# Transformer layer with indexed top-k attention, gated feed-forward, per-layer embedding gate

A Trainium2 kernel in Tile, and a series of changes to it. Each change is traced through the code, then its result is given.

The kernel runs one layer over 256 rows, held as two row tiles of 128. Weights arrive as 53 packed chunks; for each, ScalarE copies `raw` into an F32R tile `hi` and VectorE subtracts `hi` from `raw` to give `lo`, so that matmuls accumulate three products in PSUM. Most chunks rotate through three slots for each of the `wp` tags `raw`, `hi` and `lo`, and a few borrow idle slots of other pools. TensorE runs in the order in which the code issues its work, with attention steps placed between projection matmuls by `tick`; the other engines are ordered by tracked dependencies and slot releases, except that a last `manual_schedule` block also names ScalarE and VectorE. Hidden FFN blocks are transposed through VectorE and DRAM against a permuted `w_down`, and the end normalises and stores both row tiles.

## The inputs

The reference program's inputs, by name, type and shape:

~~~text
x: float32 [1, 256, 1024]
p: float32 [1, 1, 256, 256]
g_attn: float32 [1, 1024]
w_in: float32 [1, 1024, 2500]
g_idx_k: float32 [1, 64]
w_out: float32 [1, 1024, 1024]
g_ffn: float32 [1, 1024]
w_gate: float32 [1, 1024, 2816]
w_up: float32 [1, 1024, 2816]
w_down: float32 [1, 2816, 1024]
g_ple: float32 [1, 1024]
w_ple_gate: float32 [1, 1024, 1024]
w_ple_proj: float32 [1, 256, 1024]
g_final: float32 [1024]
~~~

## The kernel

This version passes the check below.

~~~python
from contextlib import ExitStack
import concourse.bass as bass
import concourse.tile as tile
from concourse import mybir
from concourse.masks import make_identity
from concourse._compat import with_exitstack
F32 = mybir.dt.float32
F32R = mybir.dt.float32r
BF16 = mybir.dt.bfloat16
I32 = mybir.dt.int32
AF = mybir.ActivationFunctionType
ALU = mybir.AluOpType
AX = mybir.AxisListType
P = 128
D = 1024
KD = D // P
NT = 2
DFF = 2816
KF = DFF // P
NQ = 512
EPS = 1e-6
BIG = 1e30
NEG = -3.0e38
SENT = -3.3e38
TOPK = 64
LOOK = 3
WARM = 33
NS = 2
W0 = 452
AW = 1 + 256 + W0
URG = 100
IN_GROUPS = [(512, 964), (964, 1476), (1476, 1988), (1988, 2500), (0, 512)]
FF_BLOCKS = [(b * NQ, min(NQ, DFF - b * NQ)) for b in range((DFF + NQ - 1) // NQ)]
def _chunks():
    out = []
    order = [(1, k, 1) for k in range(NS)] + [(1, k, 2) for k in range(NS, KD, 2)]
    order += [(g, k, 4) for g in range(2, 5) for k in (0, 4)]
    out += [(f"g{g}", k, nk, IN_GROUPS[g][1] - IN_GROUPS[g][0], "w_in", IN_GROUPS[g][0]) for g, k, nk in order]
    out.append(("pp", 0, 2, D, "w_ple_proj", 0))
    out += [("wo", k0, 2, D, "w_out", 0) for k0 in (4, 6, 0, 2)]
    for b, (f0, fw) in enumerate(FF_BLOCKS):
        if 2 * fw > NQ:
            out += [(f"f{b}_{j}", k0, 4, fw, w, f0) for j, w in enumerate(("w_gate", "w_up")) for k0 in (0, 4)]
        else:
            out += [(f"f{b}_0", k0, 4, 2 * fw, ("w_gate", "w_up"), f0) for k0 in (0, 4)]
    out += [("wd", k0, 2, D, "w_down", 0) for k0 in range(0, KF, 2)]
    out += [(f"pg{c}", k0, 4, NQ, "w_ple_gate", c * NQ) for c in range(2) for k0 in (0, 4)]
    return out
CHUNKS = _chunks()
@with_exitstack
def layer_kernel(
    ctx: ExitStack,
    tc: tile.TileContext,
    xa: bass.AP,
    x: bass.AP,
    pT: bass.AP,
    w: bass.AP,
    g_k: bass.AP,
    g_ffn: bass.AP,
    g_ple: bass.AP,
    g_fin: bass.AP,
    cs: bass.AP,
    out: bass.AP,
):
    nc = tc.nc
    ctx.enter_context(tc.manual_schedule(engines={mybir.EngineType.PE}))
    cst = ctx.enter_context(tc.tile_pool(name="cst", bufs=1))
    wp = ctx.enter_context(tc.tile_pool(name="wp", bufs=3))
    act = ctx.enter_context(tc.tile_pool(name="act", bufs=1))
    sm = ctx.enter_context(tc.tile_pool(name="sm", bufs=2))
    ps_acc = ctx.enter_context(tc.tile_pool(name="ps_acc", bufs=4, space=bass.MemoryType.PSUM))
    ps_aux = ctx.enter_context(tc.tile_pool(name="ps_aux", bufs=4, space=bass.MemoryType.PSUM))
    def acc(name):
        return ps_acc.tile([P, NQ], F32, tag="acc", name=name)
    def aux(name):
        return ps_aux.tile([P, NQ], F32, tag="aux", name=name)
    chunks, off = [], 0
    for kind, k0, nk, width, _, _ in CHUNKS:
        n = P * nk * width
        chunks.append((kind, k0, w[off : off + n].rearrange("(p n) -> p n", p=P), nk, width))
        off += n
    index = {(c[0], c[1]): i for i, c in enumerate(chunks)}
    ready = {}
    state = {"hi": 0, "lo": 0}
    tiles = {}
    def load(upto):
        while state["hi"] <= min(upto, len(chunks) - 1):
            i = state["hi"]
            kind, k0, src, nk, cw = chunks[i]
            n = nk * cw
            if nk == 1:
                raw = a2.tile([P, n], F32, tag="pr", name=f"raw{i}", bufs=4)
            elif kind == "g1":
                if k0 < 6:
                    if k0 == 2:
                        state["g1"] = act.tile([P, 2048], F32, tag="yH", name="raw_g1")
                    raw = state["g1"][:, (k0 - 2) // 2 * n : (k0 // 2) * n]
                else:
                    raw = act.tile([P, n], F32, tag="yL", name=f"raw{i}")
            else:
                raw = wp.tile([P, 2048], F32, tag="raw", name=f"raw{i}")
            nc.sync.dma_start(raw[:, :n], src)
            if i == len(chunks) - 1:
                hi = state["ff"].tile([P, 2048], F32R, tag="hidH", name=f"hi{i}", bufs=1)
            elif nk == 1:
                hi = a2.tile([P, n], F32R, tag="rt2", name=f"hi{i}")
            elif kind == "g1":
                hi = at.tile([P, n], F32R, tag={2: "qbT", 4: "kbT", 6: "vb"}[k0], name=f"hi{i}")
            else:
                hi = wp.tile([P, 2048], F32R, tag="hi", name=f"hi{i}")
            step = cw * max(1, min(nk, 1024 // cw))
            for o in range(0, n, step):
                nc.scalar.copy(hi[:, o : o + step], raw[:, o : o + step])
            tiles[i] = (raw, hi)
            state["hi"] += 1
    def split(upto):
        load(upto)
        while state["lo"] <= min(upto, len(chunks) - 1):
            i = state["lo"]
            kind, k0, src, nk, cw = chunks[i]
            n = nk * cw
            raw, hi = tiles.pop(i)
            if i == len(chunks) - 1:
                lo = state["ff"].tile([P, 2048], F32R, tag="hidL", name=f"lo{i}", bufs=1)
            elif nk == 1:
                lo = a2.tile([P, n], F32R, tag="r0", name=f"lo{i}")
            elif kind == "g1":
                if k0 < 6:
                    if k0 == 2:
                        state["g1l"] = act.tile([P, 2048], F32R, tag="pp", name="lo_g1")
                    lo = state["g1l"][:, (k0 - 2) // 2 * n : (k0 // 2) * n]
                else:
                    lo = at.tile([P, n], F32R, tag="idxT", name=f"lo{i}")
            else:
                lo = wp.tile([P, 2048], F32R, tag="lo", name=f"lo{i}")
            step = cw * max(1, min(nk, 1024 // cw))
            for o in range(0, n, step):
                e = o + step
                nc.vector.tensor_tensor(
                    lo[:, o:e], raw[:, o:e], hi[:, o:e].bitcast(F32), op=ALU.subtract
                )
            ready[i] = (
                hi[:, :n].rearrange("p (k w) -> p k w", k=nk),
                lo[:, :n].rearrange("p (k w) -> p k w", k=nk),
            )
            state["lo"] += 1
    def need(kind, k0):
        i = index[(kind, k0)]
        load(i + LOOK)
        ahead = (1 if k0 == 0 else 2) if kind in ("g2", "g3", "g4") else 0
        split(i + ahead)
        return ready[i]
    def mm3(ps, aH, aL, wH, wL, start, stop):
        nc.tensor.matmul(ps, aH, wH, start=start, stop=False)
        nc.tensor.matmul(ps, aH, wL, start=False, stop=False)
        nc.tensor.matmul(ps, aL, wH, start=False, stop=stop)
    def urgent():
        return tc.high_priority(offset=URG)
    def tsl(t):
        return slice(t * P, (t + 1) * P)
    def rsqrt(m, n, name):
        y = sm.tile([P, n], F32, tag=f"rs_y{n}", name=f"{name}_y", bufs=6)
        i = sm.tile([P, n], I32, tag=f"rs_i{n}", name=f"{name}_i")
        a = sm.tile([P, n], F32, tag=f"rs_a{n}", name=f"{name}_a")
        h = sm.tile([P, n], F32, tag=f"rs_h{n}", name=f"{name}_h")
        nc.vector.tensor_scalar(i, m.bitcast(I32), 1, None, op0=ALU.arith_shift_right)
        nc.vector.tensor_scalar(y.bitcast(I32), i, -1.0, float(0x5F3759DF), op0=ALU.mult, op1=ALU.add)
        nc.vector.tensor_scalar(h, m, -0.5, None, op0=ALU.mult)
        for _ in range(3):
            if n == 1:
                nc.vector.scalar_tensor_tensor(a, y, h, y, op0=ALU.mult, op1=ALU.mult)
            else:
                nc.vector.tensor_tensor(a, y, y, op=ALU.mult)
                nc.vector.tensor_tensor(a, a, h, op=ALU.mult)
            nc.vector.scalar_tensor_tensor(y, a, 1.5, y, op0=ALU.add, op1=ALU.mult)
        return y
    actx = ExitStack()
    at = actx.enter_context(tc.tile_pool(name="at", bufs=1))
    a2 = actx.enter_context(tc.tile_pool(name="a2", bufs=2))
    wz = wp.tile([P, P], BF16, tag="pTr", name="wz", bufs=1)
    nc.vector.memset(wz, 0.0)
    wps = aux("warm")
    for i in range(WARM):
        nc.tensor.matmul(wps[:, :P], wz, wz, start=i == 0, stop=i == WARM - 1)
    XH = act.tile([P, KD, 256], F32R, tag="XH", name="XH")
    XL = act.tile([P, KD, 256], F32R, tag="XL", name="XL")
    g0 = {}
    pair = {}
    def load_a(k):
        if k < NS:
            raw = a2.tile([P, AW], F32, tag="pT", name=f"a{k}", bufs=2)
            hi = a2.tile([P, W0], F32R, tag="lg", name=f"ahi{k}")
            lo = a2.tile([P, W0], F32R, tag="rel", name=f"alo{k}")
        else:
            if k % 2 == 0:
                pair["raw"] = wp.tile([P, 2048], F32, tag="raw", name=f"a{k}")
                pair["hi"] = wp.tile([P, 2048], F32R, tag="hi", name=f"ahi{k}")
                pair["lo"] = wp.tile([P, 2048], F32R, tag="lo", name=f"alo{k}")
            j = k % 2
            raw = pair["raw"][:, j * AW : (j + 1) * AW]
            hi = pair["hi"][:, j * W0 : (j + 1) * W0]
            lo = pair["lo"][:, j * W0 : (j + 1) * W0]
        nc.sync.dma_start(raw, xa[k * P * AW : (k + 1) * P * AW].rearrange("(p n) -> p n", p=P))
        gain, xk, wk = raw[:, 0:1], raw[:, 1:257], raw[:, 257:AW]
        nc.scalar.activation(XH[:, k, :], xk, AF.Copy, scale=gain)
        if k == 0:
            nc.vector.tensor_copy(hi, wk)
        else:
            nc.scalar.copy(hi, wk)
        nc.vector.scalar_tensor_tensor(
            XL[:, k, :], xk, gain, XH[:, k, :].bitcast(F32), op0=ALU.mult, op1=ALU.subtract
        )
        nc.vector.tensor_tensor(lo, wk, hi.bitcast(F32), op=ALU.subtract)
        g0[k] = (hi, lo)
    for k in range(KD):
        load_a(k)
        if k < NS:
            split(k)
    split(NS + 2)
    load(NS + 3)
    h = act.tile([P, NT, D], F32, tag="h", name="h")
    nc.sync.dma_start(h, x)
    cst_cs = cst.tile([P, NT, P], F32, tag="cs", name="cst_cs")
    nc.sync.dma_start(cst_cs, cs)
    gk = cst.tile([P, 64], F32, tag="gk", name="gk")
    nc.sync.dma_start(gk, g_k.partition_broadcast(P))
    mm = sm.tile([P, 2 * NT], F32, tag="mm", name="mm")
    m_x = mm[:, 0:NT]
    ssx = sm.tile([P, NT], F32, tag="ssx", name="ssx")
    for t in range(NT):
        junk = wp.tile([P, D], BF16, tag="pTr", name=f"junk{t}", bufs=1)
        nc.scalar.activation(junk, h[:, t, :], AF.Square, accum_out=ssx[:, t : t + 1])
    load(NS + 5)
    ident = cst.tile([P, P], F32, tag="ident", name="ident")
    make_identity(nc, ident)
    ones = cst.tile([P, 1], F32, tag="ones", name="ones")
    nc.gpsimd.memset(ones, 1.0)
    with actx:
        cadd = at.tile([P, 256], F32, tag="cadd", name="cadd")
        init = at.tile([P, 256], F32, tag="init", name="init")
        for tl, fill in ((cadd, BIG), (init, NEG)):
            nc.gpsimd.memset(tl, 0.0)
            nc.gpsimd.affine_select(
                out=tl[:, P:256], in_=tl[:, P:256], pattern=[[-1, P]], compare_op=ALU.is_ge,
                fill=fill, base=0, channel_multiplier=1,
            )
        kcs = at.tile([P, NT, P], F32, tag="kcs", name="kcs")
        qcs = at.tile([P, NT, P], F32, tag="qcs", name="qcs")
        yH = act.tile([P, KD, 256], F32R, tag="yH", name="yH")
        yL = act.tile([P, KD, 256], F32R, tag="yL", name="yL")
        idxT = at.tile([P, 4, 256], F32, tag="idxT", name="idxT")
        qbT = at.tile([P, 4, 256], F32, tag="qbT", name="qbT")
        kbT = at.tile([P, 4, 256], F32, tag="kbT", name="kbT")
        r0b = at.tile([P, NT, 8, 64], F32, tag="qaT", name="r0b")
        va = at.tile([P, NT, 64], F32, tag="va", name="va")
        vb = at.tile([P, NT, NQ], F32, tag="vb", name="vb")
        w4 = at.tile([P, NT, 4], F32, tag="w4", name="w4")
        dmask = at.tile([P, NT, 256], F32, tag="dmask", name="dmask")
        plan = {}
        def tick(*key):
            for f in plan.pop(key, ()):
                f()
        def piece(g, pss, k, ts):
            if g == 0:
                (wH, wL), r = g0[k], slice(None)
            else:
                c0 = max(c[1] for c in chunks if c[0] == f"g{g}" and c[1] <= k)
                wH, wL = need(f"g{g}", c0)
                wH, wL = wH[:, k - c0, :], wL[:, k - c0, :]
            width = wH.shape[1]
            for n, (aT, wT) in enumerate(((XH, wH), (XL, wH), (XH, wL)) if len(ts) > 1 and k else ((XH, wH), (XH, wL), (XL, wH))):
                for t in ts:
                    nc.tensor.matmul(
                        pss[t][:, :width], aT[:, k, tsl(t)], wT,
                        start=k == 0 and n == 0, stop=k == KD - 1 and n == 2,
                    )
        def group(g, pss, first=0):
            for i in range(first, KD):
                for k in (i - i % 2, i - i % 2 + 1):
                    piece(g, pss, k, (i % 2,))
                tick(f"g{g}", i)
        def rope(dst, src, tab, nh, name):
            t2 = a2.tile([P, 8, 64], F32, tag="rt2", name=f"{name}_t2")
            nc.vector.tensor_tensor(dst, src, tab[:, 0:64].unsqueeze(1).to_broadcast([P, nh, 64]), op=ALU.mult)
            nc.vector.tensor_tensor(
                t2[:, :nh, 0:32], src[:, :, 32:64], tab[:, 64:96].unsqueeze(1).to_broadcast([P, nh, 32]), op=ALU.mult
            )
            nc.vector.tensor_tensor(
                t2[:, :nh, 32:64], src[:, :, 0:32], tab[:, 96:128].unsqueeze(1).to_broadcast([P, nh, 32]), op=ALU.mult
            )
            nc.vector.tensor_tensor(dst, dst, t2[:, :nh, :], op=ALU.add)
        r0s = {}
        rxk = {}
        def norm_g0(pss):
            mv = sm.tile([P, NT, 2], F32, tag="mv", name="mv", bufs=1)
            for t in range(NT):
                st = sm.tile([P, 6], F32, tag="st", name=f"st{t}")
                nc.vector.bn_stats(st, pss[t][:, 384:448])
                nc.vector.bn_aggr(mv[:, t, :], st)
            nc.vector.tensor_scalar(m_x, ssx, 1.0 / D, EPS, op0=ALU.mult, op1=ALU.add)
            nc.vector.scalar_tensor_tensor(mm[:, NT : 2 * NT], m_x, EPS, mv[:, :, 1], op0=ALU.mult, op1=ALU.add)
            rr = rsqrt(mm, 2 * NT, "rx")
            rx, sk = rr[:, 0:NT], rr[:, NT : 2 * NT]
            rq = sm.tile([P, NT], F32, tag="rq", name="rq", bufs=1)
            nc.vector.tensor_scalar(rq, rx, -0.125, None, op0=ALU.mult)
            rxk["rx"] = rx
            for t in range(NT):
                nc.vector.tensor_scalar(kcs[:, t, :], cst_cs[:, t, :], rx[:, t : t + 1], None, op0=ALU.mult)
            for t in range(NT):
                nc.gpsimd.tensor_scalar(qcs[:, t, :], cst_cs[:, t, :], rq[:, t : t + 1], None, op0=ALU.mult)
            state["sk"] = mv, sk
        def evac_g0(pss):
            rx, (mv, sk) = rxk["rx"], state["sk"]
            for t in range(NT):
                nc.scalar.activation(va[:, t, :], pss[t][:, 64:128], AF.Copy, scale=rx[:, t : t + 1])
                nc.vector.tensor_scalar(
                    w4[:, t, :], pss[t][:, 448:452], rx[:, t : t + 1], 0.0625, op0=ALU.mult, op1=ALU.mult
                )
            for t in range(NT):
                r0 = r0b[:, t, :, :]
                kn = sm.tile([P, 64], F32, tag="kn", name=f"kn{t}")
                nc.vector.tensor_scalar(
                    kn, pss[t][:, 384:448], mv[:, t, 0:1], sk[:, t : t + 1], op0=ALU.subtract, op1=ALU.mult
                )
                nc.vector.tensor_tensor(kn, kn, gk, op=ALU.mult)
                rope(r0[:, 6:8, :], kn.unsqueeze(1).to_broadcast([P, 2, 64]), cst_cs[:, t, :], 2, f"ki{t}")
                rope(r0[:, 0:6, :], pss[t][:, 0:384].rearrange("p (h d) -> p h d", d=64), kcs[:, t, :], 6, f"r0{t}")
                nc.vector.tensor_copy(r0[:, 1, :], r0[:, 0, :])
                r0s[t] = r0
        def transpose4(src, dstT, t, name):
            pt = aux(name)
            for b in range(4):
                nc.tensor.transpose(pt[:, b * P : (b + 1) * P], src[:, b * P : (b + 1) * P], ident)
            with urgent():
                nc.scalar.copy(dstT[:, :, tsl(t)], pt.rearrange("p (b n) -> p b n", b=4))
        def tp_idx(t):
            transpose4(r0s[t].rearrange("p h d -> p (h d)"), idxT, t, f"tidx{t}")
        ropes = {}
        def evac_rope(g, pss, tabs, name):
            for t in range(NT):
                r = a2.tile([P, 8, 64], F32, tag="r0", name=f"{name}{t}")
                rope(r, pss[t].rearrange("p (h d) -> p h d", d=64), tabs[:, t, :], 8, f"{name}{t}")
                ropes[(g, t)] = r
        def tp_rope(g, t, dstT):
            transpose4(ropes[(g, t)].rearrange("p h d -> p (h d)"), dstT, t, f"tr{g}{t}")
        scores = {}
        def qk_idx(t):
            n = (t + 1) * P
            s = scores[t] = a2.tile([P, 256], F32, tag="score", name=f"score{t}")
            off = 256 - n
            rels = []
            for e in range(2):
                ps = aux(f"qki{t}_{e}")
                r = slice(64 * e, 64 * e + 64)
                for i in range(2):
                    nc.tensor.matmul(
                        ps[:, i * n : (i + 1) * n], idxT[r, 1 + i, tsl(t)], idxT[r, 3, 0:n], start=True, stop=True
                    )
                rel = a2.tile([P, NQ], F32, tag="rel", name=f"rel{t}_{e}")
                nc.scalar.activation(rel[:, : 2 * n], ps[:, : 2 * n], AF.Relu)
                rels.append(rel)
            for hd in range(4):
                i = hd // 2
                prev = init[:, off:256] if hd == 0 else s[:, :n]
                nc.vector.scalar_tensor_tensor(
                    s[:, :n], rels[hd % 2][:, i * n : (i + 1) * n], w4[:, t, hd : hd + 1], prev, op0=ALU.mult, op1=ALU.add
                )
        def topk(t):
            n = (t + 1) * P
            off = 256 - n
            s = scores[t]
            m8 = sm.tile([P, 8], F32, tag="m8", name=f"m8_{t}")
            for _ in range(TOPK // 8):
                nc.vector.max(m8, s[:, :n])
                nc.vector.match_replace(s[:, :n], m8, s[:, :n], SENT)
            nc.vector.tensor_scalar(dmask[:, t, :n], s[:, :n], -3.2e38, BIG, op0=ALU.is_gt, op1=ALU.mult)
            nc.vector.tensor_tensor(dmask[:, t, :n], dmask[:, t, :n], cadd[:, off:256], op=ALU.max)
        class Unit:
            def __init__(self, kind, t, h0):
                self.kind, self.t, self.h0 = kind, t, h0
                self.n = (t + 1) * P
                self.nb = NQ // self.n
                self.name = f"{kind}{t}{h0}"
            def qk(self):
                t, n, nb = self.t, self.n, self.nb
                nh = 2 * nb
                pss = [aux(f"qk_{self.name}{e}") for e in range(2)]
                for i in range(nb):
                    for e in range(2):
                        r = slice(64 * e, 64 * e + 64)
                        pair = self.h0 // 2 + i
                        if self.kind == "a":
                            q, k = qaT[r, pair, tsl(t)], idxT[r, 0, 0:n]
                        else:
                            q, k = qbT[r, pair, tsl(t)], kbT[r, pair, 0:n]
                        nc.tensor.matmul(pss[e][:, i * n : (i + 1) * n], q, k, start=True, stop=True)
                mask = dmask[:, t, :n] if self.kind == "a" else cadd[:, 256 - n : 256]
                self.pr = []
                mn = sm.tile([P, 8], F32, tag="mn", name=f"mn_{self.name}", bufs=3)
                su = sm.tile([P, 8], F32, tag="su", name=f"su_{self.name}", bufs=3)
                rc = sm.tile([P, 8], F32, tag="rc", name=f"rc_{self.name}", bufs=3)
                for e in range(2):
                    ps = pss[e]
                    lg = a2.tile([P, NQ], F32, tag="lg", name=f"lg_{self.name}{e}")
                    pr = a2.tile([P, NQ], F32, tag="pr", name=f"pr_{self.name}{e}", bufs=4)
                    for i in range(nb):
                        sl = slice(i * n, (i + 1) * n)
                        j = e * nb + i
                        nc.vector.tensor_tensor_reduce(
                            lg[:, sl], ps[:, sl], mask, 1.0, 3.0e38, ALU.add, ALU.min, mn[:, j : j + 1]
                        )
                    for i in range(nb):
                        sl = slice(i * n, (i + 1) * n)
                        j = e * nb + i
                        nc.scalar.activation(
                            pr[:, sl], lg[:, sl], AF.Exp, bias=mn[:, j : j + 1], scale=-1.0, accum_out=su[:, j : j + 1]
                        )
                    je = slice(e * nb, (e + 1) * nb)
                    nc.vector.reciprocal(rc[:, je], su[:, je])
                    p3 = pr.rearrange("p (i n) -> p i n", i=nb)
                    nc.vector.tensor_tensor(p3, p3, rc[:, je].unsqueeze(2).to_broadcast([P, nb, n]), op=ALU.mult)
                    self.pr.append(pr)
                self.pT = a2.tile([P, 2, NQ], F32, tag="pT", name=f"pT_{self.name}", bufs=2)
            def tp(self, e):
                pt = aux(f"pt_{self.name}{e}")
                for b in range(4):
                    nc.tensor.transpose(pt[:, b * P : (b + 1) * P], self.pr[e][:, b * P : (b + 1) * P], ident)
                with urgent():
                    nc.scalar.copy(self.pT[:, e, :], pt)
            def pv(self):
                t, nb = self.t, self.nb
                ns = t + 1
                pv = aux(f"pv_{self.name}")
                for i in range(nb):
                    for s in range(ns):
                        for e in range(2):
                            hd = self.h0 + 2 * i + e
                            v = va[:, s, :] if self.kind == "a" else vb[:, s, hd * 64 : (hd + 1) * 64]
                            b = i * ns + s
                            nc.tensor.matmul(
                                pv[64 * e : 64 * e + 64, i * P : (i + 1) * P],
                                v, self.pT[:, e, b * P : (b + 1) * P], start=s == 0, stop=s == ns - 1,
                            )
                k0 = (0 if self.kind == "a" else 4) + self.h0 // 2
                src = pv[:, : nb * P].rearrange("p (k n) -> p k n", k=nb)
                with urgent():
                    nc.scalar.copy(yH[:, k0 : k0 + nb, tsl(t)], src)
                    nc.vector.tensor_tensor(
                        yL[:, k0 : k0 + nb, tsl(t)], src, yH[:, k0 : k0 + nb, tsl(t)].bitcast(F32), op=ALU.subtract
                    )
        B = [Unit("b", t, h0) for t, h0 in ((0, 0), (1, 0), (1, 4))]
        A = [Unit("a", t, h0) for t, h0 in ((0, 0), (1, 0), (1, 4))]
        def at_tick(key, *fs):
            plan.setdefault(key, []).extend(fs)
        def tp(u, e):
            return lambda: u.tp(e)
        at_tick(("g3", 2), lambda: tp_rope(1, 0, qbT))
        at_tick(("g3", 3), lambda: tp_rope(1, 1, qbT))
        at_tick(("g3", 4), lambda: tp_idx(0))
        at_tick(("g3", 5), lambda: tp_idx(1))
        at_tick(("g3", 7), lambda: qk_idx(0))
        at_tick(("g4", 0), lambda: qk_idx(1), lambda: tp_rope(2, 0, kbT))
        at_tick(("g4", 1), lambda: tp_rope(2, 1, kbT))
        at_tick(("g4", 2), B[0].qk)
        at_tick(("g4", 3), B[1].qk)
        at_tick(("g4", 5), tp(B[0], 0))
        at_tick(("g4", 6), tp(B[0], 1))
        at_tick(("g4", 6), B[2].qk)
        at_tick(("g4", 7), B[0].pv, lambda: topk(0))
        at_tick(("pp", 0), tp(B[1], 0))
        at_tick(("pp", 0), lambda: topk(1))
        at_tick(("pp", 1), tp(B[1], 1))
        at_tick(("pp", 2), tp(B[2], 0))
        at_tick(("pp", 3), B[1].pv, tp(B[2], 1), lambda: tp_rope(4, 0, qaT))
        at_tick(("wb", 0), A[0].qk, lambda: tp_rope(4, 1, qaT))
        at_tick(("wb", 1), B[2].pv)
        at_tick(("wb", 2), A[1].qk)
        at_tick(("wb", 3), tp(A[0], 0))
        at_tick(("wb", 4), tp(A[0], 1))
        at_tick(("wb", 5), A[0].pv, A[2].qk)
        at_tick(("wb", 6), tp(A[1], 0))
        at_tick(("wb", 7), tp(A[1], 1))
        at_tick(("wa", 0), A[1].pv, tp(A[2], 0))
        at_tick(("wa", 1), tp(A[2], 1))
        at_tick(("wa", 2), A[2].pv)
        p0 = [aux(f"g0_{t}") for t in range(NT)]
        p1 = [acc(f"g1_{t}") for t in range(NT)]
        for k in range(KD):
            piece(0, p0, k, range(NT))
            if k < NS:
                piece(1, p1, k, range(NT))
        split(NS + 3)
        norm_g0(p0)
        split(NS + 4)
        group(1, p1, NS)
        rx = rxk["rx"]
        evac_rope(1, p1, qcs, "qb")
        split(NS + 5)
        evac_g0(p0)
        p2 = [acc(f"g2_{t}") for t in range(NT)]
        group(2, p2)
        evac_rope(2, p2, kcs, "kb")
        p3 = [acc(f"g3_{t}") for t in range(NT)]
        group(3, p3)
        for t in range(NT):
            nc.scalar.activation(vb[:, t, :], p3[t], AF.Copy, scale=rx[:, t : t + 1])
        p4 = [acc(f"g4_{t}") for t in range(NT)]
        qaT = at.tile([P, 4, 256], F32, tag="qaT", name="qaT")
        group(4, p4)
        evac_rope(4, p4, qcs, "qa")
        pp = act.tile([P, NT, D], F32, tag="pp", name="pp")
        pTr = wp.tile([P, 512], F32, tag="pTr", name="pTr", bufs=1)
        pTH = wp.tile([P, 2, 256], F32R, tag="pTH", name="pTH", bufs=1)
        pTL = wp.tile([P, 2, 256], F32R, tag="pTL", name="pTL", bufs=1)
        nc.sync.dma_start(pTr, pT)
        nc.scalar.copy(pTH.rearrange("p k n -> p (k n)"), pTr)
        nc.vector.tensor_tensor(
            pTL.rearrange("p k n -> p (k n)"), pTr, pTH.rearrange("p k n -> p (k n)").bitcast(F32), op=ALU.subtract
        )
        for t in range(NT):
            for c in range(2):
                ps = acc(f"pp{t}{c}")
                wH, wL = need("pp", 0)
                cc = slice(c * NQ, (c + 1) * NQ)
                for k in range(2):
                    mm3(ps, pTH[:, k, tsl(t)], pTL[:, k, tsl(t)], wH[:, k, cc], wL[:, k, cc], k == 0, k == 1)
                nc.scalar.copy(pp[:, t, cc], ps)
                tick("pp", 2 * t + c)
        po = {(t, c): acc(f"wo{t}{c}") for t in range(NT) for c in range(2)}
        def wo_mms(kk, t, c):
            wH, wL = need("wo", kk - kk % 2)
            cc = slice(c * NQ, (c + 1) * NQ)
            mm3(po[(t, c)], yH[:, kk, tsl(t)], yL[:, kk, tsl(t)], wH[:, kk % 2, cc], wL[:, kk % 2, cc], kk == 4, kk == 3)
        for t in range(NT):
            for kk in (4, 5, 6, 7):
                for c in range(2):
                    wo_mms(kk, t, c)
                tick("wb", 4 * t + kk - 4)
        i = 0
        for c in range(2):
            for kk in range(4):
                wo_mms(kk, 0, c)
                if kk % 2:
                    tick("wa", i)
                    i += 1
    gB = {}
    for nm, g in (("ffn", g_ffn), ("ple", g_ple), ("fin", g_fin)):
        gB[nm] = act.tile([P, D], F32, tag="gB", name=f"gB{nm}", bufs=2)
        nc.sync.dma_start(gB[nm], g.partition_broadcast(P))
    dram = ctx.enter_context(tc.tile_pool(name="dram", bufs=3, space=bass.MemoryType.DRAM))
    ff = state["ff"] = ctx.enter_context(tc.tile_pool(name="ff", bufs=2))
    hgs = {}
    def pre(t, c, g, ps):
        cc = slice(c * NQ, (c + 1) * NQ)
        with urgent():
            nc.vector.tensor_tensor(h[:, t, cc], h[:, t, cc], ps, op=ALU.add)
        hg = act.tile([P, NQ], F32, tag="hg", name=f"hg_{g}{t}{c}", bufs=3)
        with urgent():
            nc.vector.tensor_tensor(hg, h[:, t, cc], gB[g][:, cc], op=ALU.mult)
        hgs[(t, c)] = hg
    def trn(t, c, XHn, XLn, name):
        hg = hgs[(t, c)]
        pt = aux(f"ht_{name}{t}{c}")
        for b in range(4):
            nc.tensor.transpose(pt[:, b * P : (b + 1) * P], hg[:, b * P : (b + 1) * P], ident)
        pv = pt.rearrange("p (b n) -> p b n", b=4)
        kk = slice(4 * c, 4 * c + 4)
        with urgent():
            nc.scalar.copy(XHn[:, kk, tsl(t)], pv)
            nc.vector.tensor_tensor(XLn[:, kk, tsl(t)], pv, XHn[:, kk, tsl(t)].bitcast(F32), op=ALU.subtract)
    FH = act.tile([P, KD, 256], F32R, tag="XH", name="FH")
    FL = act.tile([P, KD, 256], F32R, tag="XL", name="FL")
    for c in range(2):
        pre(0, c, "ffn", po[(0, c)])
    for kk in range(4):
        wo_mms(kk, 1, 0)
    trn(0, 0, FH, FL, "f")
    pre(1, 0, "ffn", po[(1, 0)])
    for kk in range(4):
        wo_mms(kk, 1, 1)
        if kk == 1:
            trn(0, 1, FH, FL, "f")
    pre(1, 1, "ffn", po[(1, 1)])
    def rstd_h(t, name):
        s1 = sm.tile([P, 1], F32, tag="ss1", name=f"ss_{name}{t}")
        m1 = sm.tile([P, 1], F32, tag="m1", name=f"m_{name}{t}")
        sqt = ff.tile([P, D], BF16, tag="sg", name=f"sq_{name}{t}", bufs=3)
        nc.scalar.activation(sqt, h[:, t, :], AF.Square, accum_out=s1)
        nc.vector.tensor_scalar(m1, s1, 1.0 / D, EPS, op0=ALU.mult, op1=ALU.add)
        return rsqrt(m1, 1, f"{name}{t}")
    hidH = ff.tile([P, KF, 256], F32R, tag="hidH", name="hidH", bufs=1)
    hidL = ff.tile([P, KF, 256], F32R, tag="hidL", name="hidL", bufs=1)
    rf = {0: rstd_h(0, "f")}
    def hid_out(b, t, hid, w):
        tb = ff.tile([P, NQ], F32, tag="hidB", name=f"hidb{b}{t}", bufs=2)
        nc.vector.transpose(tb[:, :w], hid[:, :w])
        dr = dram.tile([P, NQ], F32, tag="hidD", name=f"hidd{b}{t}")
        nc.sync.dma_start(dr[:, :w], tb[:, :w])
        return b, t, w, dr
    def hid_in(b, t, w, dr):
        ht = ff.tile([P, NQ], F32, tag="hidt", name=f"hidt{b}{t}", bufs=2)
        n = w // 4
        for g in range(4):
            nc.sync.dma_start(
                ht[32 * g : 32 * g + 32, :w].rearrange("p (s n) -> p s n", s=4),
                dr[:, g * n : g * n + n].rearrange("(s j) n -> j s n", s=4),
            )
        return b, t, w, ht
    def hid_split(b, t, w, ht):
        nb = w // P
        pv = ht[:, :w].rearrange("p (s b i) -> p b s i", s=4, b=nb)
        kk = slice(4 * b, 4 * b + nb)
        hH = hidH[:, kk, tsl(t)].rearrange("p b (s i) -> p b s i", s=4)
        nc.scalar.copy(hH, pv)
        nc.vector.tensor_tensor(
            hidL[:, kk, tsl(t)].rearrange("p b (s i) -> p b s i", s=4), pv, hH.bitcast(F32), op=ALU.subtract
        )
    hq = {"out": [], "in": []}
    def hid_step(*new):
        if hq["in"]:
            hid_split(*hq["in"].pop(0))
        if hq["out"]:
            hq["in"].append(hid_in(*hq["out"].pop(0)))
        if new:
            hq["out"].append(hid_out(*new))
    for b, (f0, w) in enumerate(FF_BLOCKS):
        pgu = {}
        both = 2 * w <= NQ
        cw = 2 * w if both else w
        for j in range(1 if both else 2):
            for t in range(NT):
                ps = acc(f"ff{b}{t}{j}")
                for k in range(KD):
                    wH, wL = need(f"f{b}_{j}", k - k % 4)
                    mm3(
                        ps[:, :cw], FH[:, k, tsl(t)], FL[:, k, tsl(t)], wH[:, k % 4, :], wL[:, k % 4, :],
                        k == 0, k == KD - 1,
                    )
                    if (b, j, t) == (0, 0, 0) and k in (4, 7):
                        trn(1, int(k == 7), FH, FL, "f")
                pgu[(j, t)] = ps
                if b == 0 and (j, t) == (0, 0):
                    rf[1] = rstd_h(1, "f")
                if j == 0:
                    sg = ff.tile([P, NQ], F32, tag="sg", name=f"sg{b}{t}", bufs=3)
                    nc.scalar.activation(sg[:, :w], ps[:, :w], AF.Silu, scale=rf[t])
                    pgu[("s", t)] = sg
                if j == 1 or both:
                    up = ps[:, cw - w : cw]
                    hid = ff.tile([P, NQ], F32, tag="hid", name=f"hid{b}{t}", bufs=2)
                    nc.vector.scalar_tensor_tensor(
                        hid[:, :w], up, rf[t], pgu[("s", t)][:, :w], op0=ALU.mult, op1=ALU.mult
                    )
                    hid_step(b, t, hid, w)
    pd = {(t, c): acc(f"wd{t}{c}") for t in range(NT) for c in range(2)}
    TAILK = KF - 4
    def wd_mms(k, t, c):
        wH, wL = need("wd", k - k % 2)
        cc = slice(c * NQ, (c + 1) * NQ)
        mm3(pd[(t, c)], hidH[:, k, tsl(t)], hidL[:, k, tsl(t)], wH[:, k % 2, cc], wL[:, k % 2, cc], k == 0, k == KF - 1)
    for t, c in ((0, 0), (0, 1), (1, 0), (1, 1)):
        for k in range(2):
            wd_mms(k, t, c)
    for k in range(2, TAILK):
        for t in range(NT):
            for c in range(2):
                wd_mms(k, t, c)
        if k in (2, 6):
            hid_step()
    UH = act.tile([P, KD, 256], F32R, tag="XH", name="UH")
    UL = act.tile([P, KD, 256], F32R, tag="XL", name="UL")
    for t in range(NT):
        for c in range(2):
            for k in range(TAILK, KF):
                wd_mms(k, t, c)
                if (t, c, k) == (1, 1, TAILK + 1):
                    trn(0, 1, UH, UL, "u")
            pre(t, c, "ple", pd[(t, c)])
            if (t, c) == (1, 0):
                trn(0, 0, UH, UL, "u")
    ru = {0: rstd_h(0, "u")}
    def ple_mms(t, c, ps, o, w, hook=None):
        for k in range(KD):
            wH, wL = need(f"pg{c}", k - k % 4)
            mm3(
                ps[:, :w], UH[:, k, tsl(t)], UL[:, k, tsl(t)], wH[:, k % 4, o : o + w], wL[:, k % 4, o : o + w],
                k == 0, k == KD - 1,
            )
            if hook:
                hook(k)
    def ple_evac(t, f0, w, ps, prev, mid=None):
        cc = slice(f0, f0 + w)
        sg = ff.tile([P, NQ], F32, tag="sg", name=f"sgp{t}{f0}", bufs=3)
        nc.scalar.activation(sg[:, :w], ps[:, :w], AF.Sigmoid, scale=ru[t])
        nc.vector.tensor_tensor(sg[:, :w], sg[:, :w], pp[:, t, cc], op=ALU.mult)
        nc.vector.tensor_tensor(h[:, t, cc], h[:, t, cc], sg[:, :w], op=ALU.add)
        sqt = ff.tile([P, NQ], F32, tag="hid", name=f"sq_o{t}{f0}", bufs=2)
        s3 = sm.tile([P, 1], F32, tag="s3", name=f"s3{t}{f0}")
        if prev is None and t == 0:
            nc.scalar.activation(sqt[:, :w], h[:, t, cc], AF.Square, accum_out=s3)
        else:
            nc.vector.tensor_tensor_reduce(
                sqt[:, :w], h[:, t, cc], h[:, t, cc], 1.0, 0.0 if prev is None else prev, ALU.mult, ALU.add, s3
            )
        if mid:
            mid()
        if t == 0:
            nc.gpsimd.tensor_tensor(h[:, t, cc], h[:, t, cc], gB["fin"][:, cc], op=ALU.mult)
        else:
            nc.vector.tensor_tensor(h[:, t, cc], h[:, t, cc], gB["fin"][:, cc], op=ALU.mult)
        return s3
    def hook(k):
        if k in (4, 7):
            trn(1, int(k == 7), UH, UL, "u")
    eps = cst.tile([P, 1], F32, tag="eps", name="eps")
    nc.gpsimd.memset(eps, EPS)
    ps = acc("pg00")
    ple_mms(0, 0, ps, 0, NQ, hook)
    ru[1] = rstd_h(1, "u")
    sp = ple_evac(0, 0, NQ, ps, None)
    ps = acc("pg01")
    ple_mms(0, 1, ps, 0, NQ)
    sp = ple_evac(0, NQ, NQ, ps, sp)
    s0 = sp
    ps = acc("pg10")
    ple_mms(1, 0, ps, 0, NQ)
    with tc.manual_schedule(engines={mybir.EngineType.PE, mybir.EngineType.Activation, mybir.EngineType.DVE}):
        m = sm.tile([P, 1], F32, tag="m3", name="m30")
        nc.vector.tensor_scalar(m, s0, 1.0 / D, EPS, op0=ALU.mult, op1=ALU.add)
        r = rsqrt(m, 1, "o0")
        def out0():
            for a in (0, NQ):
                nc.scalar.activation(h[:, 0, a : a + NQ], h[:, 0, a : a + NQ], AF.Copy, scale=r)
                nc.sync.dma_start(out[tsl(0), a : a + NQ], h[:, 0, a : a + NQ])
        sp = ple_evac(1, 0, NQ, ps, None, out0)
        rt = sm.tile([P, 1], F32, tag="m3", name="rt")
        sums = [sp]
        for j in range(2):
            ps = acc(f"pg11{j}")
            ple_mms(1, 1, ps, j * 256, 256)
            sums.append(ple_evac(1, NQ + j * 256, 256, ps, sums[-1]))
        nc.scalar.activation(rt, sums[-1], AF.Sqrt, bias=eps, scale=1.0 / D)
        r = sm.tile([P, 1], F32, tag="m3r", name="r1")
        nc.vector.reciprocal(r, rt)
        cut = 384
        nc.vector.tensor_scalar(h[:, 1, cut:], h[:, 1, cut:], r, None, op0=ALU.mult)
        nc.sync.dma_start(out[tsl(1), cut:], h[:, 1, cut:])
        nc.scalar.activation(h[:, 1, :cut], h[:, 1, :cut], AF.Copy, scale=r)
        nc.scalar.dma_start(out[tsl(1), :cut], h[:, 1, :cut])
_INS = ["xa", "x", "pT", "w", "g_k", "g_ffn", "g_ple", "g_fin", "cs"]
_OUTS = [((256, D), "float32")]
def _tables():
    import numpy as np
    inv = (np.float64(10000.0) ** (-np.arange(32) / 32)).astype(np.float32)
    ang = (np.arange(256, dtype=np.float32)[:, None] * inv[None, :]).astype(np.float64)
    c, s = np.cos(ang).astype(np.float32), np.sin(ang).astype(np.float32)
    tab = np.concatenate([c, c, -s, s], axis=1)
    return np.ascontiguousarray(tab.reshape(2, P, P).transpose(1, 0, 2))
def _pack(inputs):
    import numpy as np
    a = {k: np.asarray(v) for k, v in inputs.items()}
    def rows(w):
        return np.ascontiguousarray(w.reshape(-1, P, w.shape[-1]).transpose(1, 0, 2))
    xT = a["x"][0].T.reshape(KD, P, 256)
    gT = a["g_attn"][0].reshape(KD, P, 1)
    w0 = a["w_in"][0][:, IN_GROUPS[0][0] : IN_GROUPS[0][1]].reshape(KD, P, W0)
    def cols(names, r0, r1, c0, width):
        names = names if isinstance(names, tuple) else (names,)
        n = width // len(names)
        return np.concatenate([a[name][0][r0:r1, c0 : c0 + n] for name in names], axis=1)
    def down(m):
        parts = [m[f0 : f0 + n].reshape(4, n // P, 32, -1).transpose(1, 0, 2, 3).reshape(n, -1) for f0, n in FF_BLOCKS]
        return np.concatenate(parts, axis=0)[None]
    a["w_down"] = down(a["w_down"][0])
    flat = [rows(cols(name, k0 * P, (k0 + nk) * P, c0, width)).ravel() for _, k0, nk, width, name, c0 in CHUNKS]
    return {
        "xa": np.ascontiguousarray(np.concatenate([gT, xT, w0], axis=2)).ravel(),
        "x": rows(a["x"][0]),
        "pT": rows(np.ascontiguousarray(a["p"][0, 0].T)).reshape(P, -1),
        "w": np.concatenate(flat),
        "g_k": a["g_idx_k"][0],
        "g_ffn": a["g_ffn"][0],
        "g_ple": a["g_ple"][0],
        "g_fin": a["g_final"],
        "cs": _tables(),
    }
def kernel(**inputs):
    import numpy as _np
    import concourse.bacc as _bacc
    import concourse.tile as _tile
    from concourse import mybir as _mybir
    from concourse.bass_utils import run_bass_kernel_spmd as _run
    packed = _pack(inputs)
    nc = _bacc.Bacc("TRN2", target_bir_lowering=False, num_devices=1)
    arrays, args = {}, []
    for name in _INS:
        a = _np.ascontiguousarray(packed[name])
        arrays[f"in_{name}_dram"] = a
        args.append(nc.dram_tensor(f"in_{name}_dram", a.shape, _mybir.dt.from_np(a.dtype), kind="ExternalInput").ap())
    for i, (shape, dtype) in enumerate(_OUTS):
        dt = _mybir.dt.from_np(_np.dtype(dtype))
        args.append(nc.dram_tensor(f"out_{i}_dram", shape, dt, kind="ExternalOutput").ap())
    with _tile.TileContext(nc) as tc:
        layer_kernel(tc, *args)
    r = _run(nc, [arrays], core_ids=[0])
    return r.results[0]["out_0_dram"].reshape(1, 256, D)
~~~

## The check

Each version is built for the chip and then run in the instruction-level simulator with its race detector on. The run must end, and the outputs must be finite and agree with the reference within bounds. A version can fail by a data race (a PSUM bank conflict among them), a semaphore race, a deadlock, NaN or inf, wrong values, a read of memory that it has not written, or a refusal by the build. The simulator fills memory that was never written with NaN and refuses most reads of bytes that still belong to an earlier tile. Tile gives a tile its slot at its first write; tiles of one tag take their slots in the order in which the code first writes them, while other ready work may be reordered; a deadlock over slots is found when the kernel is built.

## Change 1, to the kernel above

~~~diff
--- before.py
+++ after.py
@@ -104,8 +104,6 @@
                 hi = state["ff"].tile([P, 2048], F32R, tag="hidH", name=f"hi{i}", bufs=1)
             elif nk == 1:
                 hi = a2.tile([P, n], F32R, tag="rt2", name=f"hi{i}")
-            elif kind == "g1":
-                hi = at.tile([P, n], F32R, tag={2: "qbT", 4: "kbT", 6: "vb"}[k0], name=f"hi{i}")
             else:
                 hi = wp.tile([P, 2048], F32R, tag="hi", name=f"hi{i}")
             step = cw * max(1, min(nk, 1024 // cw))
@@ -124,13 +122,6 @@
                 lo = state["ff"].tile([P, 2048], F32R, tag="hidL", name=f"lo{i}", bufs=1)
             elif nk == 1:
                 lo = a2.tile([P, n], F32R, tag="r0", name=f"lo{i}")
-            elif kind == "g1":
-                if k0 < 6:
-                    if k0 == 2:
-                        state["g1l"] = act.tile([P, 2048], F32R, tag="pp", name="lo_g1")
-                    lo = state["g1l"][:, (k0 - 2) // 2 * n : (k0 // 2) * n]
-                else:
-                    lo = at.tile([P, n], F32R, tag="idxT", name=f"lo{i}")
             else:
                 lo = wp.tile([P, 2048], F32R, tag="lo", name=f"lo{i}")
             step = cw * max(1, min(nk, 1024 // cw))
@@ -147,8 +138,7 @@
     def need(kind, k0):
         i = index[(kind, k0)]
         load(i + LOOK)
-        ahead = (1 if k0 == 0 else 2) if kind in ("g2", "g3", "g4") else 0
-        split(i + ahead)
+        split(i)
         return ready[i]
     def mm3(ps, aH, aL, wH, wL, start, stop):
         nc.tensor.matmul(ps, aH, wH, start=start, stop=False)
~~~

The change gives the two-row g1 chunks hi and lo tiles from the rotating wp tags instead of borrowed at and act slots, and makes need split only the chunk it was asked for. Two things are to be checked: whether the hi and lo slots of wp are freed in an order that PE's matmul sequence can reach, and whether every lo piece is written before its first matmul.

`load_a` writes three pairs into `wp`, for k = 2, 4 and 6, which fill the three slots of `hi` and of `lo`. Behind them the tags now carry chunks 2, 3 and 4 (g1 rows 2 to 7), then 5 and 6 (g2), 7 and 8 (g3). PE keeps program order: `piece(0, p0, k, range(NT))` to k = 7, then `group(1, p1, NS)`, g2, g3, g4. The g0 matmuls for k = 2 and 3 release the first pair to chunk 2; the other pairs serve chunks 3 and 4. Chunk 5 takes chunk 2's slots once `group` has run k = 2 and 3 for both row tiles. Each slot is released by matmuls issued before those of the chunk that takes it.

`need` calls `split(i)` before `return ready[i]`, and `split` assigns `ready[i]` after its subtracts cover all n elements: one step of 1024 for a two-row g1 chunk, two for n = 2048. Chunks 8 to 12 are now split inside their own `need` calls, still ahead of their matmuls, which are tracked reads of `lo`. At i = 8 the load of chunk 11 finds `raw` held by chunks 8 to 10; `split(8)` frees one, since its `lo` slot is chunk 5's, which g2's first four rows release.

Verdict: it passes the check.

Result: the version passed the check.

## Change 2, to the kernel above

~~~diff
--- before.py
+++ after.py
@@ -688,26 +688,22 @@
             )
             if hook:
                 hook(k)
-    def ple_evac(t, f0, w, ps, prev, mid=None):
+    def ple_evac(t, f0, w, ps, prev):
         cc = slice(f0, f0 + w)
         sg = ff.tile([P, NQ], F32, tag="sg", name=f"sgp{t}{f0}", bufs=3)
         nc.scalar.activation(sg[:, :w], ps[:, :w], AF.Sigmoid, scale=ru[t])
         nc.vector.tensor_tensor(sg[:, :w], sg[:, :w], pp[:, t, cc], op=ALU.mult)
         nc.vector.tensor_tensor(h[:, t, cc], h[:, t, cc], sg[:, :w], op=ALU.add)
-        sqt = ff.tile([P, NQ], F32, tag="hid", name=f"sq_o{t}{f0}", bufs=2)
+        sqt = ff.tile([P, NQ], F32, tag="hid", name=f"sq_o{t}{f0}", bufs=3)
         s3 = sm.tile([P, 1], F32, tag="s3", name=f"s3{t}{f0}")
-        if prev is None and t == 0:
+        if prev is None:
             nc.scalar.activation(sqt[:, :w], h[:, t, cc], AF.Square, accum_out=s3)
         else:
             nc.vector.tensor_tensor_reduce(
-                sqt[:, :w], h[:, t, cc], h[:, t, cc], 1.0, 0.0 if prev is None else prev, ALU.mult, ALU.add, s3
+                sqt[:, :w], h[:, t, cc], h[:, t, cc], 1.0, prev, ALU.mult, ALU.add, s3
             )
-        if mid:
-            mid()
-        if t == 0:
+        if not (t == 1 and f0 >= NQ):
             nc.gpsimd.tensor_tensor(h[:, t, cc], h[:, t, cc], gB["fin"][:, cc], op=ALU.mult)
-        else:
-            nc.vector.tensor_tensor(h[:, t, cc], h[:, t, cc], gB["fin"][:, cc], op=ALU.mult)
         return s3
     def hook(k):
         if k in (4, 7):
~~~

The change drops the mid parameter of ple_evac, takes the first sum of squares of both row tiles on ScalarE, gives sqt three buffers, and alters where the gB["fin"] product is issued. Two things are to be checked: whether each column of h is multiplied by gB["fin"] once before its store to out, and whether every call of ple_evac matches its parameter list.

Both calls for t = 0, and the one for t = 1 with f0 = 0, reach the `nc.gpsimd.tensor_tensor` product with `gB["fin"]`. The calls with t = 1 and f0 = 512 and 768 fail `if not (t == 1 and f0 >= NQ):`, and the closing lines scale `h[:, 1, cut:]` by `r` alone. Columns 512 to 1023 of the second row tile go out without the gain.

The signature is now `def ple_evac(t, f0, w, ps, prev):`, while `sp = ple_evac(1, 0, NQ, ps, None, out0)` passes six arguments. This is a second fault, but it is the third call.

The build executes these lines in order, and the first call, `sp = ple_evac(0, 0, NQ, ps, None)`, fits the signature. Its body requests `sqt = ff.tile([P, NQ], F32, tag="hid", name=f"sq_o{t}{f0}", bufs=3)`. The FFN loop has already requested tag `hid` of pool `ff` twelve times, six blocks by two row tiles, with `bufs=2`. Tiles of one tag share one set of `bufs` slots, so the counts contradict and the build stops here.

Verdict: the build refuses it.

Result: the version was refused by the build.

~~~text
AssertionError: In a pool, same tags must have the same bufs, align_bytes and offset, but bufs 3 != 2 or align_bytes 32 != 32 or offset None != None for hid
  line 800, in kernel: layer_kernel(tc, *args)
  line 716, in layer_kernel: sp = ple_evac(0, 0, NQ, ps, None)
  line 697, in ple_evac: sqt = ff.tile([P, NQ], F32, tag="hid", name=f"sq_o{t}{f0}", bufs=3)
~~~

## Change 3, to the kernel above

~~~diff
--- before.py
+++ after.py
@@ -547,7 +547,6 @@
     for nm, g in (("ffn", g_ffn), ("ple", g_ple), ("fin", g_fin)):
         gB[nm] = act.tile([P, D], F32, tag="gB", name=f"gB{nm}", bufs=2)
         nc.sync.dma_start(gB[nm], g.partition_broadcast(P))
-    dram = ctx.enter_context(tc.tile_pool(name="dram", bufs=3, space=bass.MemoryType.DRAM))
     ff = state["ff"] = ctx.enter_context(tc.tile_pool(name="ff", bufs=2))
     hgs = {}
     def pre(t, c, g, ps):
@@ -584,45 +583,23 @@
     def rstd_h(t, name):
         s1 = sm.tile([P, 1], F32, tag="ss1", name=f"ss_{name}{t}")
         m1 = sm.tile([P, 1], F32, tag="m1", name=f"m_{name}{t}")
-        sqt = ff.tile([P, D], BF16, tag="sg", name=f"sq_{name}{t}", bufs=3)
+        sqt = ff.tile([P, D], BF16, tag="sqt", name=f"sq_{name}{t}", bufs=1)
         nc.scalar.activation(sqt, h[:, t, :], AF.Square, accum_out=s1)
         nc.vector.tensor_scalar(m1, s1, 1.0 / D, EPS, op0=ALU.mult, op1=ALU.add)
         return rsqrt(m1, 1, f"{name}{t}")
     hidH = ff.tile([P, KF, 256], F32R, tag="hidH", name="hidH", bufs=1)
     hidL = ff.tile([P, KF, 256], F32R, tag="hidL", name="hidL", bufs=1)
     rf = {0: rstd_h(0, "f")}
-    def hid_out(b, t, hid, w):
-        tb = ff.tile([P, NQ], F32, tag="hidB", name=f"hidb{b}{t}", bufs=2)
-        nc.vector.transpose(tb[:, :w], hid[:, :w])
-        dr = dram.tile([P, NQ], F32, tag="hidD", name=f"hidd{b}{t}")
-        nc.sync.dma_start(dr[:, :w], tb[:, :w])
-        return b, t, w, dr
-    def hid_in(b, t, w, dr):
-        ht = ff.tile([P, NQ], F32, tag="hidt", name=f"hidt{b}{t}", bufs=2)
-        n = w // 4
-        for g in range(4):
-            nc.sync.dma_start(
-                ht[32 * g : 32 * g + 32, :w].rearrange("p (s n) -> p s n", s=4),
-                dr[:, g * n : g * n + n].rearrange("(s j) n -> j s n", s=4),
-            )
-        return b, t, w, ht
-    def hid_split(b, t, w, ht):
+    def hid_T(b, t, hid, w):
         nb = w // P
-        pv = ht[:, :w].rearrange("p (s b i) -> p b s i", s=4, b=nb)
+        pt = aux(f"hidt{b}{t}")
+        for i in range(nb):
+            nc.tensor.transpose(pt[:, i * P : (i + 1) * P], hid[:, i * P : (i + 1) * P], ident)
+        pv = pt[:, :w].rearrange("p (b n) -> p b n", b=nb)
         kk = slice(4 * b, 4 * b + nb)
-        hH = hidH[:, kk, tsl(t)].rearrange("p b (s i) -> p b s i", s=4)
-        nc.scalar.copy(hH, pv)
-        nc.vector.tensor_tensor(
-            hidL[:, kk, tsl(t)].rearrange("p b (s i) -> p b s i", s=4), pv, hH.bitcast(F32), op=ALU.subtract
-        )
-    hq = {"out": [], "in": []}
-    def hid_step(*new):
-        if hq["in"]:
-            hid_split(*hq["in"].pop(0))
-        if hq["out"]:
-            hq["in"].append(hid_in(*hq["out"].pop(0)))
-        if new:
-            hq["out"].append(hid_out(*new))
+        nc.scalar.copy(hidH[:, kk, tsl(t)], pv)
+        nc.vector.tensor_tensor(hidL[:, kk, tsl(t)], pv, hidH[:, kk, tsl(t)].bitcast(F32), op=ALU.subtract)
+    pend = []
     for b, (f0, w) in enumerate(FF_BLOCKS):
         pgu = {}
         both = 2 * w <= NQ
@@ -641,17 +618,19 @@
                 pgu[(j, t)] = ps
                 if b == 0 and (j, t) == (0, 0):
                     rf[1] = rstd_h(1, "f")
+                if pend:
+                    hid_T(*pend.pop(0))
                 if j == 0:
                     sg = ff.tile([P, NQ], F32, tag="sg", name=f"sg{b}{t}", bufs=3)
                     nc.scalar.activation(sg[:, :w], ps[:, :w], AF.Silu, scale=rf[t])
                     pgu[("s", t)] = sg
                 if j == 1 or both:
                     up = ps[:, cw - w : cw]
-                    hid = ff.tile([P, NQ], F32, tag="hid", name=f"hid{b}{t}", bufs=2)
+                    hid = ff.tile([P, NQ], F32, tag="hid", name=f"hid{b}{t}", bufs=3)
                     nc.vector.scalar_tensor_tensor(
                         hid[:, :w], up, rf[t], pgu[("s", t)][:, :w], op0=ALU.mult, op1=ALU.mult
                     )
-                    hid_step(b, t, hid, w)
+                    pend.append((b, t, hid, w))
     pd = {(t, c): acc(f"wd{t}{c}") for t in range(NT) for c in range(2)}
     TAILK = KF - 4
     def wd_mms(k, t, c):
@@ -665,8 +644,8 @@
         for t in range(NT):
             for c in range(2):
                 wd_mms(k, t, c)
-        if k in (2, 6):
-            hid_step()
+        if k == 6:
+            hid_T(*pend.pop(0))
     UH = act.tile([P, KD, 256], F32R, tag="XH", name="UH")
     UL = act.tile([P, KD, 256], F32R, tag="XL", name="UL")
     for t in range(NT):
@@ -694,7 +673,7 @@
         nc.scalar.activation(sg[:, :w], ps[:, :w], AF.Sigmoid, scale=ru[t])
         nc.vector.tensor_tensor(sg[:, :w], sg[:, :w], pp[:, t, cc], op=ALU.mult)
         nc.vector.tensor_tensor(h[:, t, cc], h[:, t, cc], sg[:, :w], op=ALU.add)
-        sqt = ff.tile([P, NQ], F32, tag="hid", name=f"sq_o{t}{f0}", bufs=2)
+        sqt = ff.tile([P, NQ], F32, tag="hid", name=f"sq_o{t}{f0}", bufs=3)
         s3 = sm.tile([P, 1], F32, tag="s3", name=f"s3{t}{f0}")
         if prev is None and t == 0:
             nc.scalar.activation(sqt[:, :w], h[:, t, cc], AF.Square, accum_out=s3)
@@ -768,10 +747,6 @@
         names = names if isinstance(names, tuple) else (names,)
         n = width // len(names)
         return np.concatenate([a[name][0][r0:r1, c0 : c0 + n] for name in names], axis=1)
-    def down(m):
-        parts = [m[f0 : f0 + n].reshape(4, n // P, 32, -1).transpose(1, 0, 2, 3).reshape(n, -1) for f0, n in FF_BLOCKS]
-        return np.concatenate(parts, axis=0)[None]
-    a["w_down"] = down(a["w_down"][0])
     flat = [rows(cols(name, k0 * P, (k0 + nk) * P, c0, width)).ravel() for _, k0, nk, width, name, c0 in CHUNKS]
     return {
         "xa": np.ascontiguousarray(np.concatenate([gT, xT, w0], axis=2)).ravel(),
~~~

The change transposes each hid block on TensorE through an aux tile instead of through VectorE and DRAM, drops the row permutation of w_down, and gives the rstd_h scratch its own tag. Two things are to be checked: whether pend delivers every block to hidH and hidL before the wd_mms that read it, and whether the row order of hidH matches the packed w_down.

Each `(b, t, hid, w)` is appended after the `if pend:` test of its own pass. For blocks 0 to 4, (b, 0) is popped in the pass j = 1, t = 1, and (b, 1) in the first pass of block b + 1. Block 5 has one j: its t = 0 pass pops (4, 1) and its t = 1 pass pops (5, 0). That makes 11 of 12 entries, and `if k == 6:` pops (5, 1), which writes k = 20 and 21 for t = 1. By then `wd_mms` has read k = 0 to 6 only; 20 and 21 are read in the tail that starts at TAILK = 18. Every block is written ahead of its readers.

`hid_T` puts hidden unit 512b + 128i + p at partition p, index 4b + i, so index k holds unit 128k + p. Without `down`, `rows` reshapes the unpermuted `w_down` by P and puts row 128k + p on partition p. Both sides agree. The transposes use `aux` banks, apart from the `acc` banks of `pd`, and both requests for tag `hid` carry `bufs=3`.

Verdict: it passes the check.

Result: the version passed the check.

## Change 4, on top of change 3

~~~diff
--- before.py
+++ after.py
@@ -104,8 +104,6 @@
                 hi = state["ff"].tile([P, 2048], F32R, tag="hidH", name=f"hi{i}", bufs=1)
             elif nk == 1:
                 hi = a2.tile([P, n], F32R, tag="rt2", name=f"hi{i}")
-            elif kind == "g1":
-                hi = at.tile([P, n], F32R, tag={2: "qbT", 4: "kbT", 6: "vb"}[k0], name=f"hi{i}")
             else:
                 hi = wp.tile([P, 2048], F32R, tag="hi", name=f"hi{i}")
             step = cw * max(1, min(nk, 1024 // cw))
@@ -124,13 +122,6 @@
                 lo = state["ff"].tile([P, 2048], F32R, tag="hidL", name=f"lo{i}", bufs=1)
             elif nk == 1:
                 lo = a2.tile([P, n], F32R, tag="r0", name=f"lo{i}")
-            elif kind == "g1":
-                if k0 < 6:
-                    if k0 == 2:
-                        state["g1l"] = act.tile([P, 2048], F32R, tag="pp", name="lo_g1")
-                    lo = state["g1l"][:, (k0 - 2) // 2 * n : (k0 // 2) * n]
-                else:
-                    lo = at.tile([P, n], F32R, tag="idxT", name=f"lo{i}")
             else:
                 lo = wp.tile([P, 2048], F32R, tag="lo", name=f"lo{i}")
             step = cw * max(1, min(nk, 1024 // cw))
@@ -147,8 +138,7 @@
     def need(kind, k0):
         i = index[(kind, k0)]
         load(i + LOOK)
-        ahead = (1 if k0 == 0 else 2) if kind in ("g2", "g3", "g4") else 0
-        split(i + ahead)
+        split(i)
         return ready[i]
     def mm3(ps, aH, aL, wH, wL, start, stop):
         nc.tensor.matmul(ps, aH, wH, start=start, stop=False)
~~~

The change moves the hi and lo tiles of the two-row g1 chunks into the three-slot wp tags and removes the extra split-ahead for g2, g3 and g4. Two things are to be checked: whether split(i) alone leaves each ready entry complete before piece reads it, and whether the load_a pairs release their wp slots without waiting on any g1 chunk queued behind them.

`need` runs `load(i + LOOK)`, then `split(i)`, then returns `ready[i]`. `split` walks `state["lo"]` up to i and assigns each entry after subtracting all n elements, so `piece` receives tiles whose writes are already tracked. Chunks 5, 6 and 7 are split by `split(NS + 3)`, `split(NS + 4)` and `split(NS + 5)`; 8, 9 and 10 inside `need`. At i = 8 the load of chunk 11 finds `raw` held by chunks 8 to 10, but `split(8)` needs only chunk 8 and a `lo` slot that g2's first four rows release, so it frees a `raw` slot.

The pairs for k = 2, 4 and 6 fill three slots of `hi` and `lo`. Their last readers are the g0 matmuls. On PE, before those end, stand the warm-up and `piece(1, p1, k, range(NT))` for k = 0 and 1, whose chunks have `nk == 1` and live in `a2` under `rt2` and `r0`. The pairs thus wait on none of chunks 2, 3 and 4, which take their slots in turn before `group(1, p1, NS)` reads them.

Verdict: it passes the check.

Result: the version passed the check.

## Change 5, on top of change 3

~~~diff
--- before.py
+++ after.py
@@ -217,7 +217,6 @@
         if k < NS:
             split(k)
     split(NS + 2)
-    load(NS + 3)
     h = act.tile([P, NT, D], F32, tag="h", name="h")
     nc.sync.dma_start(h, x)
     cst_cs = cst.tile([P, NT, P], F32, tag="cs", name="cst_cs")
@@ -230,7 +229,7 @@
     for t in range(NT):
         junk = wp.tile([P, D], BF16, tag="pTr", name=f"junk{t}", bufs=1)
         nc.scalar.activation(junk, h[:, t, :], AF.Square, accum_out=ssx[:, t : t + 1])
-    load(NS + 5)
+    load(NS + 3)
     ident = cst.tile([P, P], F32, tag="ident", name="ident")
     make_identity(nc, ident)
     ones = cst.tile([P, 1], F32, tag="ones", name="ones")
@@ -268,7 +267,7 @@
                 wH, wL = need(f"g{g}", c0)
                 wH, wL = wH[:, k - c0, :], wL[:, k - c0, :]
             width = wH.shape[1]
-            for n, (aT, wT) in enumerate(((XH, wH), (XL, wH), (XH, wL)) if len(ts) > 1 and k else ((XH, wH), (XH, wL), (XL, wH))):
+            for n, (aT, wT) in enumerate(((XH, wH), (XL, wH), (XH, wL)) if len(ts) > 1 else ((XH, wH), (XH, wL), (XL, wH))):
                 for t in ts:
                     nc.tensor.matmul(
                         pss[t][:, :width], aT[:, k, tsl(t)], wT,
~~~

The change issues fewer weight loads ahead of the first matmuls, stopping at NS + 3 after the junk activations, and uses the XH, XL, XH product order at k == 0 too. Two things are to be checked: whether each pss[t] still starts once and accumulates all three products, and whether every later split or need loads its chunk first, with slots obtainable in that order.

`start=k == 0 and n == 0` and `stop=k == KD - 1 and n == 2` depend on position, and both tuples list the same three pairs with `(XH, wH)` first. For each t, the k = 0 pass of g0 and of g1 issues one start and two accumulating matmuls, in the order XH·wH, XL·wH, XH·wL. The Trainium skill's PSUM page says that a starting matmul clears written bits over its whole 2 KiB bank. Each `pss[t]` is 512 fp32, one bank of its own, so the start for t = 1 leaves t = 0 intact.

`split` opens with `load(upto)`, and `need` with `load(i + LOOK)`, before either reads `tiles` or `ready`. After `load(NS + 3)` chunks 0 to 5 are loaded; chunk 6 comes with `split(NS + 4)`, and chunk 7 with `need` for g1 row 6, where i = 4. The `wp` order stays three pairs, then 5, 6, 7. Chunk 5's `hi` and `lo` take the first pair's slots after g0's k = 3, and 6 and 7 take the next two. PE reads g0 first, then g2 and g3, so each release precedes its need.

Verdict: it passes the check.

Result: the version passed the check.
